# A change to a kernel

A Trainium2 kernel in raw Bass. Each change is traced through the code before it is run; then its result is given, and at the end why.

## The inputs

From the reference program:

~~~python
D_MODEL = 1024
BATCH = 1
SEQ = 512
DEPTH = 2
CHUNK = 64
N_MIXERS = 2
POOL_WINDOWS = (2, 4, 8, 16)
N_POOL_GROUPS = len(POOL_WINDOWS)
POOL_GROUP_DIM = D_MODEL // N_POOL_GROUPS
SGU_BLOCK = 128
SGU_GROUPS = 4
SGU_DIM = D_MODEL
SGU_GROUP_DIM = SGU_DIM // SGU_GROUPS
N_MEM = 256
MEM_HEADS = 4
MEM_HEAD_DIM = D_MODEL // MEM_HEADS
D_FF = 4 * D_MODEL
EPS = 1e-6
N_A_LAYERS = (DEPTH + 1) // 2
N_B_LAYERS = DEPTH // 2
kernel_name = "hybrid_pool_sgu_memory_trunk"
_drawn_inputs = setup_inputs
def setup_inputs(seed: int = 0) -> dict:
    key = jax.random.key(seed)
    ks = jax.random.split(key, 24)
    f32 = jnp.float32
    def nrm(k, shape, scale):
        return jax.random.normal(k, shape, f32) * scale
    def gain(k, shape):
        return 1.0 + 0.05 * jax.random.normal(k, shape, f32)
    out_scale = 0.5
    return {
        "x": jax.random.normal(ks[0], (BATCH, SEQ, D_MODEL), f32),
        "mem": jax.random.normal(ks[1], (BATCH, N_MEM, D_MODEL), f32),
        "norm_mix_g": gain(ks[2], (DEPTH, D_MODEL)),
        "norm_mem_g": gain(ks[3], (DEPTH, D_MODEL)),
        "norm_memkv_g": gain(ks[4], (DEPTH, D_MODEL)),
        "norm_ffn_g": gain(ks[5], (DEPTH, D_MODEL)),
        "final_norm_g": gain(ks[6], (D_MODEL,)),
        "pool_w": nrm(ks[7], (N_A_LAYERS, N_POOL_GROUPS, POOL_GROUP_DIM, POOL_GROUP_DIM), POOL_GROUP_DIM ** -0.5),
        "pool_scale": 0.5 + 0.05 * jax.random.normal(ks[8], (N_A_LAYERS, D_MODEL), f32),
        "sgu_w_in": nrm(ks[9], (N_B_LAYERS, D_MODEL, 2 * SGU_DIM), D_MODEL ** -0.5),
        "sgu_ln_g": gain(ks[10], (N_B_LAYERS, SGU_DIM)),
        "sgu_ln_b": nrm(ks[11], (N_B_LAYERS, SGU_DIM), 0.02),
        "sgu_w_s": nrm(ks[12], (N_B_LAYERS, SGU_GROUPS, SGU_BLOCK, SGU_BLOCK), 0.5 * SGU_BLOCK ** -0.5),
        "sgu_b_s": gain(ks[13], (N_B_LAYERS, SGU_GROUPS, SGU_BLOCK)),
        "sgu_w_out": nrm(ks[14], (N_B_LAYERS, SGU_DIM, D_MODEL), out_scale * SGU_DIM ** -0.5),
        "mem_w_q": nrm(ks[15], (DEPTH, D_MODEL, D_MODEL), D_MODEL ** -0.5),
        "mem_w_kv": nrm(ks[16], (DEPTH, D_MODEL, 2 * D_MODEL), D_MODEL ** -0.5),
        "mem_w_o": nrm(ks[17], (DEPTH, D_MODEL, D_MODEL), out_scale * D_MODEL ** -0.5),
        "ffn_w1": nrm(ks[18], (DEPTH, D_MODEL, D_FF), D_MODEL ** -0.5),
        "ffn_w2": nrm(ks[19], (DEPTH, D_FF, D_MODEL), out_scale * D_FF ** -0.5),
    }
def setup_inputs(seed=0):
    import zlib
    import numpy as np
    out = dict(_drawn_inputs(seed))
    spreads = {}
    factors = {'norm_mem_g': 8.0, 'norm_memkv_g': 8.0, 'sgu_ln_g': 8.0, 'sgu_ln_b': 8.0, 'sgu_b_s': 4.402}
    for name, (base, spread) in spreads.items():
        noise = np.random.default_rng([zlib.crc32(name.encode()), seed]).standard_normal(out[name].shape)
        drawn = base * np.exp(spread * noise) if base else spread * noise
        out[name] = __import__('jax').numpy.asarray(drawn.astype(out[name].dtype))
    for name, factor in factors.items():
        out[name] = (out[name] * factor).astype(out[name].dtype)
    return out
~~~

## The kernel

This version passes the check below. Parts that the changes do not touch are left out, as marked.

~~~python
import numpy as np
import concourse.bass as bass
from concourse import mybir
F32 = mybir.dt.float32
F32R = mybir.dt.float32r
ALU = mybir.AluOpType
ACT = mybir.ActivationFunctionType
AX_X = mybir.AxisListType.X
P = 128
D = 1024
S = 512
NMEM = 256
# ... lines 13 to 16 left out
ST = S // P
NT = NMEM // P
FB = FF // D
EPS = 1e-6
# ... lines 21 to 24 left out
RING = 4
AHEAD = RING - 1
BANKS = 8
# ... lines 28 to 54 left out
STAGE = {"P1": ("sum", 0), "P5": ("sum", 1), "P6": ("sum", 2), "P4": ("sum", 3), "P3": ("22", 0), "P7": ("22", 1),
         "P2": ("21", 0)}
SUM_BUFFER = {"sum": 0, "22": 2, "21": 4}
ADDS = {"P1": ("sum", "12"), "P5": ("sum", "22"), "P3": ("22", "12"), "P6": ("sum", "21")}
REFILLS = {"P2": "21", "P7": "22", "P4": "11"}
PAIR_X, PAIR_A, PAIR_Y, PAIR_E = 0, 2, 4, 6
ROWS_PAIR = {"P1": PAIR_X, "P6": PAIR_X, "P7": PAIR_X, "P4": PAIR_X, "P2": PAIR_Y, "P5": PAIR_Y, "P3": PAIR_Y}
UPS_PAIR = {"P1": PAIR_A, "P6": PAIR_A, "P7": PAIR_A, "P4": PAIR_A, "P2": PAIR_E, "P5": PAIR_E, "P3": PAIR_E}
ROWS_PART = {"P1": (0, 0), "P2": (0, 0), "P5": (1, 1), "P3": (0, 1), "P6": (0, 1), "P7": (1, 1), "P4": (1, 0)}
# ... lines 64 to 66 left out
def rows_pair(b, p):
    if b < FB - 1:
        return ROWS_PAIR[p]
    return {PAIR_X: PAIR_E, PAIR_Y: PAIR_A if p == "P2" else PAIR_Y}[ROWS_PAIR[p]]
def ups_pair(b, p):
    return PAIR_X if b == 0 and p in ("P5", "P3") else UPS_PAIR[p]
def slot_of(b, p):
    return LAST_SLOTS[p] if b == FB - 1 else (len(ORDER) * b + ORDER.index(p)) % 3
# ... lines 75 to 81 left out
    at, base = 0, {}
# ... lines 83 to 87 left out
    at, raw, table = 0, 0, []
# ... lines 89 to 97 left out
class Numbers:
    def __init__(self):
        self.bank = {}
# ... lines 101 to 104 left out
        self.ready = {}
# ... lines 106 to 115 left out
    def add(self, key, *kinds, at=None):
        maps = {"bank": self.bank, "ready": self.ready, "hi": self.hi, "lo": self.lo, "z": self.z}
        for kind in kinds:
            if kind == "bank":
                p = self.next if at is None else at
                if at is None:
                    self.next = (p + 1) % BANKS
                self.phys[key], self.prev[key] = p, self.user.get(p, -1) + 1
                self.user[p] = self.count["bank"]
            maps[kind][key] = self.count[kind]
            self.count[kind] += 1
# ... lines 127 to 167 left out
        for part in range(2):
# ... lines 169 to 191 left out
        self.tiles("sp", 8, "bank", "ready", "z", "hi", "lo")
# ... lines 193 to 204 left out
    def attention_and_mlp(self, l):
# ... lines 206 to 208 left out
        for h in range(HEADS + 2):
# ... lines 210 to 212 left out
            if last:
                first = self.phys[f"pv{l}{h - 3}", 0] + 2
# ... lines 215 to 225 left out
                self.tiles(f"s{l}{h - 1}", 2, "bank", "ready")
# ... lines 227 to 239 left out
    def mlp_order(self, l):
        base, xs, f = self.chunk[f"f{l}"], f"xs{l}", f"f{l}"
        self.entry[l] = {at: max(self.user.get(at, -1), self.user.get(at + 1, -1)) + 1
                         for at in (PAIR_X, PAIR_A, PAIR_Y, PAIR_E)}
        self.add(f"stat_ffn{l}", "bank", at=PAIR_Y)
        for j, step in enumerate(MLP_STEPS):
            if (l,) + step == (1, "U", 0, "P3", 1):
                for n in range(4):
                    self.add(("xy", n), "ready")
            if (l,) + step == (1, "U", 0, "P6", 0):
                for n in range(4, 8):
                    self.add(("xy", n), "ready")
            if (l,) + step == (0, "D", FB - 1, "P4", 1):
                for m in range(4, 8):
# ... lines 254 to 259 stand in the diff
        for p in ("P1", "P7", "P2", "P5", "P3", "P6", "P4"):
            self.add((xs, p), "hi", "lo")
# ... lines 262 to 274 left out
def trunk_kernel(nc, x_t, x_rows, mem_t, weights, up_d, down_d, gains_d, ws_t, bs_d, lng_d, lnb_d, ident_d, band_d, last_gain_d, out):
    C = chunk_bases()
    N = Numbers()
# ... lines 278 to 280 left out
    def at(offset, name, shape, dt=F32):
        return nc.alloc_sbuf_tensor_at(name, shape, dt, offset=offset)
    def region(nbytes):
        here = place[0]
        place[0] += nbytes + (-nbytes) % 64
        return here
    KB = 1024
# ... lines 288 to 292 left out
    out_rows = at(a_off, "out_rows", [P, ST, D])
# ... lines 294 to 297 left out
    y_rows = at(b_off + tile_bytes, "y_rows", [P, ST, D])
# ... lines 299 to 301 left out
    w_hi = at(region(RING * 4 * KB), "w_hi", [P, RING, 1024], F32R)
    w_lo = at(region(RING * 4 * KB), "w_lo", [P, RING, 1024], F32R)
# ... lines 304 to 325 left out
    last_gain = at(q_off, "last_gain", [P, D])
# ... lines 327 to 334 left out
    sq = at(sq_off, "sq", [P, 2, S])
# ... lines 336 to 343 left out
          "P4": quarter_tiles(p_off, "xs_a22")}
    slots = [quarter_tiles(b_off, "slot_0"), quarter_tiles(b_off + 8 * KB, "slot_1"), quarter_tiles(p_off + 8 * KB, "slot_2")]
# ... lines 346 to 362 left out
    eps = at(region(64), "eps", [P, 1])
# ... lines 364 to 366 left out
    root_0 = at(region(64), "root_0", [P, ST])
    root_t = at(region(64), "root_t", [P, ST])
    sd_mem = at(region(64), "sd_mem", [P, NT])
    first_root = at(region(64), "first_root", [P, 1])
# ... lines 371 to 375 left out
    r_sum = at(region(64), "r_sum", [P, ST])
    bn = at(region(ST * 2 * 6 * 4), "bn", [P, ST, 2, 6])
# ... lines 378 to 385 stand in the diff
    r2 = at(region(64), "r2", [P, ST])
    negative_r2 = at(region(64), "negative_r2", [P, ST])
    assert place[0] <= nc.sbuf_usable_end, (place[0], nc.sbuf_usable_end)
    psum = nc.alloc_psum_tensor("psum", [P, BANKS, S], F32)
    def sem(name):
        return nc.alloc_semaphore(name)
    w_loaded = [sem(f"w_loaded{i}") for i in range(RING)]
# ... lines 393 to 402 left out
    out_stored = sem("out_stored")
    whi_ready = sem("whi_ready")
    wlo_ready = sem("wlo_ready")
    psum_ready = sem("psum_ready")
# ... lines 407 to 420 left out
    root_step = sem("root_step")
# ... lines 422 to 431 left out
    sdln_ready = sem("sdln_ready")
    norm_ready = sem("norm_ready")
# ... lines 434 to 443 stand in the diff
    last_added = [sem(f"last_added{i}") for i in range(2)]
    up_loaded = [sem(f"up_loaded{i}") for i in range(6)]
# ... lines 446 to 459 left out
    rows_read = sem("rows_read")
    staged_ready = sem("staged_ready")
    rows_added = [sem(f"rows_added{i}") for i in range(len(STAGED))]
    tile_ready = sem("tile_ready")
# ... lines 464 to 469 stand in the diff
    def row_gain(c):
        for name, first, l in (("k0", 0, 0), ("v0", 0, 0), ("v0b", 4, 0), ("k1", 0, 1), ("v1", 0, 1)):
            n = dict(PARTS)[name]
            if C[name] <= c < C[name] + n:
                return gain(f"kv{l}", c - C[name] + first)
        return 1.0
    def bank(key):
        return psum[:, N.phys[key], :]
    def pair(at):
        return psum[:, at:at + 2, :]
    def wide(tile):
        return tile[:].rearrange("p (b m) n -> p b (m n)", b=2)
    def step(l, kind, b, p, h):
        return C[f"f{l}"] + STEP_AT[kind, b, p, h]
# ... lines 484 to 490 left out
    def buffer(kind, b, i):
# ... lines 492 to 495 left out
        return up_22[:, i - 2, :] if i // 2 == 1 else w_raw[:, (first_raw(0) + (i if i < 2 else i - 2)) % RING, :]
# ... lines 497 to 504 left out
    def s_count(l, b, i):
        return 4 * (FB * l + b) + i
# ... lines 507 to 512 stand in the diff
        return y_rows[:, 2 * i:2 * i + 2, COLS[j]]
    assert first_raw(0) % RING == first_raw(1) % RING
    with nc.Block() as block:
        @block.sync
        def _(sp):
            def load(c, slot):
                sp.dma_start(w_raw[:, slot, :], weights[c]).then_inc(w_loaded[slot], 16)
            def quarter(l, kind, b, name, half):
                i = SUM_BUFFER["sum" if name == "11" else name] + half
                source, loaded = (up_d, up_loaded) if kind == "U" else (down_d, quarter_loaded)
                sp.dma_start(buffer(kind, b, i), source[FB * l + b, 2 * QUARTERS.index(name) + half]).then_inc(loaded[i], 16)
            def refill(l, kind, b, p):
                for half in range(2):
                    sp.wait_ge(wlo_ready, step(l, kind, b, p, half) + 1)
                    quarter(l, kind, b + 1, REFILLS[p], half)
            def mem_piece(i):
                k = slice(*MEM_PIECES[i])
                sp.dma_start(mem0_raw[:, k, :], mem_t[:, k, :]).then_inc(mem_loaded[i], 16)
            def x_half(half):
                k = slice(KT // 2 * half, KT // 2 * (half + 1))
                sp.dma_start(x[:, k, :], x_t[:, k, :]).then_inc(x_loaded[half], 16)
            def rows_half(half):
                t = slice(ST // 2 * half, ST // 2 * (half + 1))
                sp.dma_start(x_tok[:, t, :], x_rows[:, t, :]).then_inc(rows_loaded[half], 16)
            def next_load(r):
                sp.wait_ge(wlo_ready, N.split[r - RING] + 1)
# ... lines 539 to 564 left out
            def mlp_loads(l):
# ... lines 566 to 592 left out
                for half in range(2):
                    sp.wait_ge(wlo_ready, step(l, "U", FB - 1, "P7", half) + 1)
# ... lines 595 to 599 left out
            sp.wait_ge(psum_ready, N.ready["f0", "U", FB - 1, "P7", 1] + 1)
            for half in range(2):
                sp.wait_ge(x_stored[half], 16)
            sp.dma_start(x_back[:], x_saved).then_inc(x_back_loaded, 16)
            r = first_raw(0)
            for i, p in enumerate(("P4", "P2")):
                for half in range(2):
                    sp.wait_ge(wlo_ready, step(0, "U", FB - 1, p, half) + 1)
                    load(r + 2 * i + half, (r + 2 * i + half) % RING)
            for r in range(first_raw(0) + RING, first_raw(1)):
# ... lines 610 to 620 stand in the diff
            def hi_weights(c):
                if c >= CHUNKS:
                    return
                slot, r = c % RING, N.raw[c]
                if c >= RING:
                    act.wait_ge(psum_ready, N.used[c - RING] + 1)
                act.wait_ge(w_loaded[r % RING], 16 * (r // RING + 1))
                act.activation(w_hi[:, slot, :], w_raw[:, r % RING, :], ACT.Copy, scale=row_gain(c)).then_inc(whi_ready, 1)
            def hi_quarter(c):
                l, kind, b, p, half = mlp_step(c)
                part, added = STAGE[p]
                i = SUM_BUFFER[part] + half
                loaded, adds = (up_loaded, up_added) if kind == "U" else (quarter_loaded, quarter_added)
                act.wait_ge(psum_ready, N.used[c - RING] + 1)
# ... lines 635 to 644 left out
                act.activation(w_hi[:, c % RING, :], buffer(kind, b, i), ACT.Copy).then_inc(whi_ready, 1)
# ... lines 646 to 677 left out
            def row_squares(t):
# ... lines 679 to 681 left out
                squares = (z, sq)[t % 2]
                act.activation(squares[:].rearrange("p a s -> p (a s)"), x_tok[:, t, :], ACT.Square,
                               accum_out=ssq_tok[:, t:t + 1]).then_inc(rowstat_ready, 1)
# ... lines 685 to 787 left out
            def mlp(l):
                def ahead(kind, b, p, half):
                    hi_ahead(l, kind, b, p, half)
# ... lines 791 to 807 left out
                        act.activation(tile[:], tile[:], ACT.Relu, scale=1.0 if ready == "P2" else -1.0).then_inc(relu_ready, 1)
# ... lines 809 to 951 left out
                if l:
                    act.dma_start(last_gain[:], last_gain_d.partition_broadcast(P)).then_inc(gain_loaded, 16)
# ... lines 954 to 958 left out
                operand(b, "P7", a21, summed=4)
                ahead("D", b, "P6", 0)
# ... lines 961 to 966 stand in the diff
            def last_rows():
# ... lines 968 to 979 stand in the diff
                act.wait_ge(rows_read, read_count(1, b, "P6"))
                for t in range(2):
                    squares(t, 1)
                act.wait_ge(rows_read, read_count(1, b, "P2"))
# ... lines 984 to 1008 stand in the diff
                hi_residual_tile(("xt", m), "mix1", m)
                act.activation(row_sq[:, m, :], x[:, m, :], ACT.Square).then_inc(squares_ready, 1)
# ... lines 1011 to 1021 left out
            for i in range(8):
# ... lines 1023 to 1029 left out
                if i % 4 == 3:
                    for t in range(ST):
# ... lines 1032 to 1034 left out
                        act.activation(v_raw[:, t, i // 4 * 512:i // 4 * 512 + 512], bank(("sv", r)), ACT.Gelu_apprx_tanh,
                                       scale=r_tok[:, t:t + 1]).then_inc(gelu_ready, 1)
# ... lines 1037 to 1077 left out
        def _(dve):
# ... lines 1079 to 1110 left out
            root_steps = [0]
            def reciprocal_root(out_ap, sd_ap, value, nt, ready):
                def step(ins):
                    root_steps[0] += 1
                    ins.then_inc(root_step, 1)
                    dve.wait_ge(root_step, root_steps[0])
                r0, t = root_0[:, 0:nt], root_t[:, 0:nt]
                step(dve.reciprocal(r0, sd_ap))
                step(dve.tensor_tensor(t, r0, r0, ALU.mult))
                step(dve.tensor_tensor(t, t, value, ALU.mult))
                step(dve.tensor_scalar(t, t, -0.5, 1.5, ALU.mult, ALU.add))
                dve.tensor_tensor(out_ap, r0, t, ALU.mult).then_inc(ready, 1)
# ... lines 1123 to 1229 left out
            for n in range(8):
                cols = slice(n % 2 * 512, n % 2 * 512 + 512)
# ... lines 1232 to 1254 left out
            def attention(l, stat):
# ... lines 1256 to 1267 left out
                def softmax(h):
# ... lines 1269 to 1278 left out
                    dve.reciprocal(r_sum[:], row_sum[:]).then_inc(rsum_ready, 1)
                    dve.wait_ge(rsum_ready, n + 1)
                    for t in range(ST):
                        ins = dve.tensor_scalar(probs[:, t, :], probs[:, t, :], r_sum[:, t:t + 1], None, ALU.mult)
                        if t % 2:
                            ins.then_inc(taken, 1)
# ... lines 1285 to 1300 left out
                for m in range(8):
                    add_residual(f"o{l}", m)
                    lo_any(C[f"o{l}"] + m + AHEAD)
                    if m == 3:
                        lo(N.hi[f"xs{l}", "P1"], xs["P1"][1][:], xg[:, 0:4, TOK[0]], xs["P1"][0][:]).then_inc(lo_ready, 1)
# ... lines 1306 to 1315 stand in the diff
                def x_part(p, src):
                    lo(N.hi[f"xs{l}", p], xs[p][1][:], src, xs[p][0][:]).then_inc(lo_ready, 1)
# ... lines 1318 to 1341 left out
                def operand(b, p, src):
                    hi_part, lo_part = slots[slot_of(b, p)]
                    lo(N.hi[f"f{l}", b, p], lo_part[:], src[:], hi_part[:]).then_inc(lo_ready, 1)
# ... lines 1345 to 1355 left out
                def last_sum_s4(b):
                    part_done(b, "P2")
                    dve.wait_ge(s_step, s_count(l, b, 2))
                    dve.scalar_tensor_tensor(out=a12[:], in0=a12[:], scalar=-1.0, in1=last_s2[:], op0=ALU.mult,
# ... lines 1360 to 1363 left out
                def sum_s2(b):
                    part_done(b, "P1")
                    dve.wait_ge(s_step, s_count(l, b, 2))
                    dve.scalar_tensor_tensor(out=a11[:], in0=s1[:], scalar=-1.0, in1=a11[:], op0=ALU.mult,
                                             op1=ALU.subtract).then_inc(s_step, 1)
                def sum_s4(b):
                    part_done(b, "P2")
# ... lines 1371 to 1377 stand in the diff
                        dve.wait_ge(rows_added[0], 16 * (l + 1))
                    elif before in READS[b][:READS[b].index(p)]:
                        dve.wait_ge(rows_read, read_count(l, b, before))
                    elif b:
                        dve.wait_ge(rows_read, read_count(l, b - 1, before))
# ... lines 1383 to 1389 stand in the diff
                            dve.wait_ge(psum_ready, N.ready[f"f{l}", "D", b, p, 1] + 1)
                        y = y_rows[:, 2 * i + t, COLS[j]]
                        if l == b == 0 and p in ("P1", "P5", "P3", "P4"):
                            dve.tensor_scalar(y, psum[:, rows_pair(b, p) + t, :], scale[:, 2 * i + t:2 * i + t + 1], None,
                                              ALU.mult).then_inc(rows_read, 1)
                            continue
                        dve.scalar_tensor_tensor(out=y, in0=psum[:, rows_pair(b, p) + t, :], scalar=scale[:, 2 * i + t:2 * i + t + 1],
                                                 in1=y, op0=ALU.mult, op1=ALU.add).then_inc(rows_read, 1)
                def row_scales():
                    key = f"stat_ffn{l}"
                    dve.wait_ge(sums_ready, stat)
                    dve.tensor_scalar(mean_sq[:], bank(key)[:, 0:ST], 1.0 / D, EPS, ALU.mult, ALU.add).then_inc(taken, 1)
                    dve.wait_ge(taken, N.bank[key] + 1)
                    dve.reciprocal(r2[:], mean_sq[:]).then_inc(r2_step, 1)
                    dve.wait_ge(r2_step, 2 * l + 1)
                    dve.tensor_scalar(negative_r2[:], r2[:], -1.0, None, ALU.mult).then_inc(r2_step, 1)
# ... lines 1406 to 1414 left out
                dve.scalar_tensor_tensor(out=xg[:, 0:4, TOK[0]], in0=xg[:, 0:4, TOK[1]], scalar=-1.0, in1=xg[:, 0:4, TOK[0]],
                                         op0=ALU.mult, op1=ALU.subtract).then_inc(xs_step, 1)
# ... lines 1417 to 1527 left out
                read(b - 1, "P4")
# ... lines 1529 to 1535 left out
                read(b, "P3")
                operand(b, "P7", a21)
                ahead("D", b, "P6", 0)
                ahead("D", b, "P6", 1)
                read(b, "P6")
# ... lines 1541 to 1552 stand in the diff
                    tile_added(4)
                    tile_added(5)
                    for m in (4, 5):
# ... lines 1556 to 1560 left out
                    read(b, "P4")
                    for m in (6, 7):
                        lo_residual("xg_sgu", "mix1", m)
# ... lines 1564 to 1600 stand in the diff
                lo_weights(C["sv"] + i + AHEAD)
                if i == 0:
                    for m in range(4):
# ... lines 1604 to 1680 left out
        def _(pool):
# ... lines 1682 to 1701 left out
            def add_quarters(l, kind, b, p):
                part, name = ADDS[p]
# ... lines 1704 to 1711 left out
            def add_staged(l, i):
                b, p = STAGED[i]
                part = ROWS_PART[p]
                pool.wait_ge(rows_read, read_count(l, FB - 2, "P7"))
                pool.wait_ge(staged_ready, 2 * l + 2)
                pool.dma_start(y_part(*part), staged[i][:], accum_op=ALU.add).then_inc(rows_added[i], 16)
# ... lines 1718 to 1741 left out
                    pool.tensor_tensor(ssq[:], ssq[:], row_sq[:, m, :], ALU.add).then_inc(ssq_step, 1)
            sum_squares(3)
            sum_squares(4, 0, KT - 1)
# ... lines 1745 to 1750 stand in the diff
                pe.matmul(out_ap, s_hi, m_lo, start=start, stop=False)
                pe.matmul(out_ap, s_hi, m_hi, start=False, stop=False)
                return pe.matmul(out_ap, s_lo, m_hi, start=False, stop=stop)
# ... lines 1754 to 1761 left out
            def ring(c):
                s = c % RING
                return w_hi[:, s, :].rearrange("p (k n) -> p k n", k=KT), w_lo[:, s, :].rearrange("p (k n) -> p k n", k=KT)
# ... lines 1765 to 1774 left out
            def gate_rows(half):
                for quarter in range(4):
# ... lines 1777 to 1780 left out
                    for t in range(ST):
# ... lines 1782 to 1784 left out
                        for j in range(2):
# ... lines 1786 to 1788 left out
                            tok = slice(t * P, (t + 1) * P)
# ... lines 1790 to 1813 left out
            def kv_chunk(c, name, k, m_hi, m_lo):
# ... lines 1815 to 1818 left out
                for r in (0, 2, 1, 3) if c == 0 else range(2 * NT):
# ... lines 1820 to 1824 left out
                    tok, cols = slice(r // 2 * P, r // 2 * P + P), slice(r % 2 * 512, r % 2 * 512 + 512)
# ... lines 1826 to 1870 left out
            for part in range(2):
                kv_chunk(C["v0b"] + part, "v0", 4 + part, mem0_hi, mem0_lo)
                for t in range(ST):
                    for m in range(4 * part, 4 * part + 4):
# ... lines 1875 to 1883 left out
                        to = bank(key)[:, t * P:t * P + n]
                        pe.matmul(to, y_lo[:, t, dims], band_hi[:, g, min(t, 1), 0:n], start=(t == 0), stop=False,
                                  skip_group_check=True)
                        last = pe.matmul(to, y_hi[:, t, dims], band_hi[:, g, min(t, 1), 0:n], start=False, stop=(t == ST - 1),
                                         skip_group_check=True)
                        if t == 0:
                            pe.matmul(bank(key)[:, 0:PAD], y_hi[:, 0, dims], edge_lo[:, g, :], start=False, stop=False,
                                      skip_group_check=True)
# ... lines 1892 to 1895 left out
            def attention(l, stat, norm):
# ... lines 1897 to 1901 left out
                def scores(h):
                    wait_split((f"q{l}", 2 * h + 1))
                    for t in range(ST):
# ... lines 1905 to 1907 left out
                        tok = slice(t * P, (t + 1) * P)
# ... lines 1909 to 1923 left out
                def values(h):
                    for j in range(2):
                        key = (f"pv{l}{h}", j)
                        wait_bank(key)
                        cols = slice((2 * h + j) * P, (2 * h + j + 1) * P)
# ... lines 1929 to 1970 left out
            def mlp(l, stat, norm):
                def up(b, p, half):
                    c = step(l, "U", b, p, half)
                    pe.wait_ge(wlo_ready, c + 1)
                    h, lw = (w[:, c % RING, :].rearrange("p (k n) -> p k n", k=4) for w in (w_hi, w_lo))
                    x_hi, x_lo = xs[p]
                    fresh = p in ("P1", "P2", "P5")
                    for m in range(2):
                        to = psum[:, ups_pair(b, p) + half, m * NMEM:(m + 1) * NMEM]
                        tile = slice(m * P, (m + 1) * P)
                        for k in range(4):
                            pe.matmul(to, h[:, k, tile], x_lo[:, k, :], start=fresh and m == k == 0, stop=False, skip_group_check=True)
# ... lines 1983 to 1988 stand in the diff
                    wait_split((f"f{l}", b, p))
                    s_hi, s_lo = slots[slot_of(b, p)]
                    for t in tiles:
                        if tile_waits is not None:
                            pe.wait_ge(waited, tile_waits[t])
                        tok = slice(t * P, (t + 1) * P)
                        for j in range(2):
                            k = 2 * kp + j
                            cols = COLS[j]
                            first = fresh and kp == j == 0
                            to = psum[:, rows_pair(b, p) + t, :]
                            pe.matmul(to, s_hi[:, k, tok], w_lo[:, c % RING, cols], start=first, stop=False, skip_group_check=True)
                            pe.matmul(to, s_hi[:, k, tok], w_hi[:, c % RING, cols], start=False, stop=False, skip_group_check=True)
                            last = pe.matmul(to, s_lo[:, k, tok], w_hi[:, c % RING, cols], start=False,
                                             stop=(kp == 1 and j == 1), skip_group_check=True)
                        if (b, t, kp) == (FB - 1, 0, 1) and p in ("P5", "P7"):
                            last.then_inc(tile_ready, 1)
                    return last
# ... lines 2007 to 2013 left out
                def read_done(b, p):
                    pe.wait_ge(rows_read, read_count(l, b, p))
# ... lines 2016 to 2021 left out
                def rows_from_tiles(first):
                    for n in range(first, first + 4):
                        if first:
                            pe.wait_ge(rows_taken, n - 3)
                        to = psum[:, (4, 5, 6, 7)[n % 4], :]
# ... lines 2027 to 2122 left out
                down(b, "P2", 0, fresh=True).then_inc(psum_ready, 1)
                read_done(b - 1, "P3")
                down_product(b, "P5", fresh=True)
                waits = [2 * l + t + 1 for t in range(2)]
                down(b, "P3", 0, tile_waits=waits, waited=staged_ready).then_inc(psum_ready, 1)
                down(b, "P3", 1).then_inc(psum_ready, 1)
                read_done(b, "P1")
                down_product(b, "P6")
                down(b, "P2", 1).then_inc(psum_ready, 1)
                read_done(b, "P6")
                down_product(b, "P7")
                waits = [read_count(l, b, "P7", t) for t in range(2)]
                if l == 0:
                    down(b, "P4", 0, tile_waits=waits).then_inc(psum_ready, 1)
                    read_done(b, "P7")
# ... lines 2138 to 2146 stand in the diff
                    for t in range(ST):
                        last = pe.transpose(bank(("xt", m))[:, t * P:(t + 1) * P], y_rows[:, t, m * P:(m + 1) * P], ident[:])
# ... lines 2149 to 2151 left out
            for quarter in gate_rows(0):
                if quarter == 0:
                    pe.wait_ge(rows_read, read_count(0, FB - 1, "P4"))
# ... lines 2155 to 2164 left out
            for m in range(8):
                wait_bank(("sp", m))
                cols = slice(m * P, (m + 1) * P)
# ... lines 2168 to 2238 left out
    out = nc.dram_tensor("out_rows", (ST, P, D), F32, kind="ExternalOutput").ap()
# ... lines 2240 to 2242 left out
~~~

## The check

Each version is built for the chip and then run in the instruction-level simulator with its race detector on. The run must end, and the outputs must be finite and agree with the reference within bounds. A version can fail by a data race, a semaphore race, a deadlock, NaN or inf, wrong values, a read of memory that it has not written, or a refusal by the build. The simulator fills memory that was never written with NaN and refuses most reads of bytes that still belong to an earlier tile.

## Change 1, to the kernel above

~~~diff
--- before.py
+++ after.py
@@ -254,6 +254,7 @@
                     self.add(("xt", m), "ready")
             if (l,) + step == (1, "D", FB - 1, "P4", 0):
                 self.add(("last", 0), "ready")
+                self.add(("last", 1), "ready")
                 continue
             self.add((f,) + step, "ready")
             self.used[base + j] = self.count["ready"] - 1
@@ -378,8 +379,9 @@
     mv = at(region(64), "mv", [P, ST, 2])
     sd_ln = at(region(64), "sd_ln", [P, ST])
     r_ln = at(region(64), "r_ln", [P, ST])
-    half_ssq = at(region(64), "half_ssq", [P, 2, ST])
-    last_bias = at(region(64), "last_bias", [P, ST])
+    half_ssq = at(region(64), "half_ssq", [P, 3, ST])
+    last_bias = at(region(64), "last_bias", [P, 2, ST])
+    last_sum = at(region(64), "last_sum", [P, ST])
     last_ms = at(region(64), "last_ms", [P, ST])
     last_sd = at(region(64), "last_sd", [P, ST])
     last_r = at(region(64), "last_r", [P, ST])
@@ -434,10 +436,9 @@
     affine_step = sem("affine_step")
     gated_ready = sem("gated_ready")
     masked = sem("masked")
-    out_ready = [sem(f"out_ready{i}") for i in range(4)]
+    out_ready = [sem(f"out_ready{i}") for i in range(3)]
     gain_loaded = sem("gain_loaded")
     lastsq_ready = sem("lastsq_ready")
-    scaled_ready = sem("scaled_ready")
     lastbias_ready = sem("lastbias_ready")
     quarter_loaded = [sem(f"quarter_loaded{i}") for i in range(6)]
     quarter_added = [sem(f"quarter_added{i}") for i in range(4)]
@@ -464,6 +465,11 @@
     lasty_ready = sem("lasty_ready")
     lastsd_ready = sem("lastsd_ready")
     lastr_ready = sem("lastr_ready")
+    rowsum_ready = sem("rowsum_ready")
+    first_roots = sem("first_roots")
+    rows_step = sem("rows_step")
+    first_r = sem("first_r")
+    scaled_half = sem("scaled_half")
     def gain(name, m):
         i = GAINS.index(name) * 8 + m
         return gains[:, i:i + 1]
@@ -507,6 +513,7 @@
     def read_count(l, b, p, t=1):
         before = sum(2 * len(READS[a]) for a in range(b)) + l * sum(2 * len(order) for order in READS.values())
         return before + 2 * READS[b].index(p) + t + 1
+    QUARTER_COLS = (slice(0, 256), slice(256, 512))
     TOK = (slice(0, NMEM), slice(NMEM, S))
     COLS = (slice(0, 512), slice(512, 1024))
     def y_part(i, j):
@@ -610,11 +617,14 @@
                 next_load(r)
             mlp_loads(1)
             for t in range(2):
-                sp.wait_ge(out_ready[(3, 0)[t]], 1)
-                sp.dma_start(out[1 - t], out_rows[:, 1 - t, :]).then_inc(out_stored, 16)
-            for t in range(2, ST):
-                sp.wait_ge(out_ready[1], t - 1)
-                sp.dma_start(out[t, :, COLS[0]], out_rows[:, t, COLS[0]]).then_inc(out_stored, 16)
+                sp.wait_ge(out_ready[0], t + 1)
+                sp.dma_start(out[t], out_rows[:, t, :]).then_inc(out_stored, 16)
+            sp.wait_ge(out_ready[1], 1)
+            sp.dma_start(out[2, :, COLS[0]], out_rows[:, 2, COLS[0]]).then_inc(out_stored, 16)
+            sp.wait_ge(out_ready[2], 1)
+            sp.dma_start(out[2, :, COLS[1]], out_rows[:, 2, COLS[1]]).then_inc(out_stored, 16)
+            sp.wait_ge(out_ready[1], 2)
+            sp.dma_start(out[3, :, COLS[0]], out_rows[:, 3, COLS[0]]).then_inc(out_stored, 16)
             sp.wait_ge(out_stored, 16 * (2 + 2 * 2))
         @block.scalar
         def _(act):
@@ -961,6 +971,8 @@
                 ahead("D", b, "P6", 1)
                 operand(b, "P4", a22, h=2)
                 ahead("D", b, "P2", 1)
+                if l:
+                    act.activation(first_root[:], eps[:], ACT.Sqrt)
                 ahead("D", b, "P7", 0)
                 if l == 0:
                     ahead("D", b, "P7", 1)
@@ -968,12 +980,15 @@
                 def squares(t, half):
                     act.activation(sq[:, t % 2, :], y_rows[:, t, COLS[half]], ACT.Square,
                                    accum_out=half_ssq[:, half, t:t + 1]).then_inc(lastsq_ready, 1)
+                def quarter_squares(i):
+                    act.activation(sq[:, 1, QUARTER_COLS[i]], y_rows[:, 3, QUARTER_COLS[i]], ACT.Square,
+                                   accum_out=half_ssq[:, (2, 0)[i], 3:4]).then_inc(lastsq_ready, 1)
                 def row_root(t):
-                    act.wait_ge(lastsq_ready, (3, 4, 7, 8)[t])
-                    act.activation(last_sd[:, t:t + 1], half_ssq[:, 0, t:t + 1], ACT.Sqrt, bias=last_bias[:, t:t + 1],
-                                   scale=1.0 / D).then_inc(lastsd_ready, 1)
+                    act.wait_ge(lastsq_ready, (7, 9)[t - 2])
+                    act.wait_ge(lastbias_ready, t - 1)
+                    act.activation(last_sd[:, t:t + 1], half_ssq[:, 0, t:t + 1], ACT.Sqrt, bias=last_bias[:, 0, t:t + 1],
+                                   scale=4.0 / D).then_inc(lastsd_ready, 1)
                 def scaled_out(t, cols, ready):
-                    act.wait_ge(lastr_ready, max(t, 1))
                     act.activation(out_rows[:, t, cols], out_rows[:, t, cols], ACT.Copy,
                                    scale=last_r[:, t:t + 1]).then_inc(ready, 1)
                 b = FB - 1
@@ -984,25 +999,35 @@
                 for t in range(2):
                     act.wait_ge(lastsq_ready, t + 1)
                     squares(t, 0)
-                act.wait_ge(rows_read, read_count(1, b, "P7"))
-                for t in range(2, ST):
-                    act.wait_ge(lastsq_ready, t + 1)
-                    squares(t, 1)
-                act.wait_ge(lastbias_ready, 1)
-                for t in range(2):
-                    row_root(t)
+                act.wait_ge(rowsum_ready, 1)
+                act.activation(last_sd[:, 0:2], last_sum[:, 0:2], ACT.Sqrt, bias=eps[:], scale=1.0 / D).then_inc(lastsd_ready, 1)
+                act.wait_ge(rows_read, read_count(1, b, "P7", 0))
+                act.wait_ge(lastsq_ready, 3)
+                squares(2, 1)
+                act.wait_ge(first_r, 1)
+                act.wait_ge(scaled_half, 2)
+                scaled_out(0, slice(0, 1024), out_ready[0])
+                act.wait_ge(rows_read, read_count(1, b, "P7", 1))
+                act.wait_ge(lastsq_ready, 4)
+                squares(3, 1)
+                act.wait_ge(scaled_half, 3)
+                scaled_out(1, slice(0, 1024), out_ready[0])
                 act.wait_ge(lasty_ready, 1)
+                act.wait_ge(lastsq_ready, 5)
                 squares(2, 0)
                 row_root(2)
-                act.wait_ge(scaled_ready, 3)
-                scaled_out(0, slice(0, 1024), out_ready[0])
                 act.wait_ge(lasty_ready, 2)
-                squares(3, 0)
+                act.wait_ge(lastsq_ready, 6)
+                quarter_squares(0)
+                act.wait_ge(lasty_ready, 3)
+                quarter_squares(1)
                 row_root(3)
+                act.wait_ge(scaled_half, 5)
                 for t in range(2, ST):
+                    act.wait_ge(lastr_ready, t - 1)
                     scaled_out(t, COLS[1], out_ready[2])
-                    act.wait_ge(out_ready[2], t - 1)
-                    act.dma_start(out[t, :, COLS[1]], out_rows[:, t, COLS[1]]).then_inc(out_stored, 16)
+                act.wait_ge(out_ready[2], 2)
+                act.dma_start(out[3, :, COLS[1]], out_rows[:, 3, COLS[1]]).then_inc(out_stored, 16)
             attention(0, 2)
             mlp(0)
             def gate_input(m):
@@ -1306,10 +1331,11 @@
                         dve.tensor_tensor(xs_s3[:], xg[:, 0:4, TOK[0]], xg[:, 0:4, TOK[1]], ALU.subtract).then_inc(xs_step, 1)
                         dve.wait_ge(xs_step, 4 * l + 1)
                         lo(N.hi[f"xs{l}", "P7"], xs["P7"][1][:], xs_s3[:], xs["P7"][0][:]).then_inc(lo_ready, 1)
-            def gained(i, j, after):
-                dve.wait_ge(rows_read, read_count(1, FB - 1, after))
-                dve.tensor_tensor(out_rows[:, 2 * i:2 * i + 2, COLS[j]], y_part(i, j),
-                                  last_gain[:, None, COLS[j]].broadcast_to([P, 2, 512]), ALU.mult).then_inc(scaled_ready, 1)
+            def gained(rows, j, after, t):
+                dve.wait_ge(rows_read, read_count(1, FB - 1, after, t))
+                n = rows.stop - rows.start
+                dve.tensor_tensor(out_rows[:, rows, COLS[j]], y_rows[:, rows, COLS[j]],
+                                  last_gain[:, None, COLS[j]].broadcast_to([P, n, 512]), ALU.mult).then_inc(scaled_half, 1)
             def mlp(l, stat, norm):
                 def ahead(kind, b, p, half):
                     lo_ahead(l, kind, b, p, half)
@@ -1371,7 +1397,7 @@
                     dve.wait_ge(s_step, s_count(l, b, 3))
                     dve.scalar_tensor_tensor(out=a12[:], in0=a12[:], scalar=-1.0, in1=a11[:], op0=ALU.mult,
                                              op1=ALU.subtract).then_inc(s_step, 1)
-                def read(b, p, tile_waits=False):
+                def read(b, p, tile_waits=False, tiles=(0, 1)):
                     i, j = ROWS_PART[p]
                     before = PART_BEFORE[p]
                     if (b, p) == (FB - 1, "P7"):
@@ -1383,7 +1409,7 @@
                     elif l:
                         dve.wait_ge(rows_taken, 8)
                     scale = r2 if p in ("P1", "P2", "P4") else negative_r2
-                    for t in range(2):
+                    for t in tiles:
                         if tile_waits and t == 0:
                             dve.wait_ge(tile_ready, 2 * l + ("P5", "P7").index(p) + 1)
                         else:
@@ -1541,12 +1567,18 @@
                 operand(b, "P4", a22)
                 ahead("D", b, "P2", 1)
                 read(b, "P2")
-                ahead("D", b, "P7", 0)
                 if l:
                     dve.wait_ge(gain_loaded, 16)
-                    gained(0, 1, "P6")
-                read(b, "P7", tile_waits=True)
+                    gained(slice(0, 2), 1, "P6", 1)
+                    gained(slice(0, 1), 0, "P2", 0)
+                    read(b, "P7", tile_waits=True, tiles=(0,))
+                    dve.wait_ge(lastsd_ready, 1)
+                    dve.reciprocal(root_0[:, 0:2], last_sd[:, 0:2]).then_inc(first_roots, 1)
+                    ahead("D", b, "P7", 0)
+                    read(b, "P7", tiles=(1,))
                 if l == 0:
+                    ahead("D", b, "P7", 0)
+                    read(b, "P7", tile_waits=True)
                     ahead("D", b, "P7", 1)
                     part_done(b, "P7")
                     dve.wait_ge(x_back_loaded, 16)
@@ -1564,37 +1596,40 @@
                     lo_weights(C["sv"] + 2)
             def last_rows():
                 b = FB - 1
-                def row_scale(first, n):
-                    rows = slice(first, first + n)
-                    for t in range(first, first + n):
-                        dve.wait_ge(lastsq_ready, (3, 4, 7, 8)[t])
-                        dve.tensor_scalar(last_ms[:, t:t + 1], half_ssq[:, 0, t:t + 1], 1.0 / D, last_bias[:, t:t + 1],
-                                          ALU.mult, ALU.add)
-                    dve.wait_ge(lastsd_ready, first + n)
-                    reciprocal_root(last_r[:, rows], last_sd[:, rows], last_ms[:, rows], n, lastr_ready)
-                def last_sum(t, ready):
-                    dve.wait_ge(psum_ready, ready + 1)
-                    dve.scalar_tensor_tensor(out=y_rows[:, t, COLS[0]], in0=psum[:, PAIR_E + t - 2, :], scalar=r2[:, t:t + 1],
-                                             in1=y_rows[:, t, COLS[0]], op0=ALU.mult, op1=ALU.add).then_inc(lasty_ready, 1)
-                def first_columns(t, n):
-                    dve.wait_ge(lastr_ready, n)
+                def row_scale(t):
+                    def step(ins):
+                        root_steps[0] += 1
+                        ins.then_inc(root_step, 1)
+                        dve.wait_ge(root_step, root_steps[0])
+                    one = slice(t, t + 1)
+                    dve.wait_ge(lastsq_ready, (7, 9)[t - 2])
+                    dve.wait_ge(lastbias_ready, t - 1)
+                    dve.tensor_scalar(last_ms[:, one], half_ssq[:, 0, one], -4.0 / D, last_bias[:, 1, one], ALU.mult, ALU.add)
+                    dve.wait_ge(lastsd_ready, t)
+                    step(dve.reciprocal(root_0[:, one], last_sd[:, one]))
+                    step(dve.scalar_tensor_tensor(out=root_t[:, one], in0=root_0[:, one], scalar=last_ms[:, one],
+                                                  in1=root_0[:, one], op0=ALU.mult, op1=ALU.mult))
+                    dve.scalar_tensor_tensor(out=last_r[:, one], in0=root_t[:, one], scalar=3.0, in1=root_0[:, one],
+                                             op0=ALU.add, op1=ALU.mult).then_inc(lastr_ready, 1)
+                def last_sum_of(t, cols, key):
+                    dve.wait_ge(psum_ready, N.ready[key] + 1)
+                    dve.scalar_tensor_tensor(out=y_rows[:, t, cols], in0=psum[:, PAIR_E + t - 2, cols], scalar=r2[:, t:t + 1],
+                                             in1=y_rows[:, t, cols], op0=ALU.mult, op1=ALU.add).then_inc(lasty_ready, 1)
+                def first_columns(t):
+                    dve.wait_ge(lastr_ready, t - 1)
+                    dve.wait_ge(lasty_ready, (1, 3)[t - 2])
                     dve.scalar_tensor_tensor(out=out_rows[:, t, COLS[0]], in0=y_rows[:, t, COLS[0]], scalar=last_r[:, t:t + 1],
                                              in1=last_gain[:, COLS[0]], op0=ALU.mult, op1=ALU.mult).then_inc(out_ready[1], 1)
-                gained(1, 1, "P7")
-                dve.wait_ge(lastsq_ready, 6)
-                dve.tensor_scalar(last_bias[:], half_ssq[:, 1, :], 1.0 / D, EPS, ALU.mult, ALU.add).then_inc(lastbias_ready, 1)
-                dve.wait_ge(lastbias_ready, 1)
-                gained(0, 0, "P2")
-                last_sum(2, N.ready["last", 0])
-                row_scale(0, 2)
-                dve.wait_ge(lastr_ready, 1)
-                dve.wait_ge(scaled_ready, 3)
-                dve.tensor_scalar(out_rows[:, 1, :], out_rows[:, 1, :], last_r[:, 1:2], None, ALU.mult).then_inc(out_ready[3], 1)
-                last_sum(3, N.ready["f1", "D", b, "P4", 1])
-                row_scale(2, 1)
-                first_columns(2, 2)
-                row_scale(3, 1)
-                first_columns(3, 3)
+                gained(slice(1, 2), 0, "P2", 1)
+                gained(slice(2, 3), 1, "P7", 0)
+                last_sum_of(2, COLS[0], ("last", 0))
+                gained(slice(3, 4), 1, "P7", 1)
+                last_sum_of(3, QUARTER_COLS[0], ("last", 1))
+                row_scale(2)
+                last_sum_of(3, QUARTER_COLS[1], ("f1", "D", b, "P4", 1))
+                first_columns(2)
+                row_scale(3)
+                first_columns(3)
             attention(0, 2)
             mlp(0, 3, 1)
             for i in range(8):
@@ -1745,6 +1780,32 @@
             add_quarters(1, "U", 0, "P1")
             sum_squares(4, KT - 1)
             mlp(1)
+            def row_bias(t):
+                one = slice(t, t + 1)
+                src = half_ssq[:, 1, one]
+                if t == 3:
+                    pool.wait_ge(lastsq_ready, 8)
+                    pool.tensor_tensor(last_sum[:, one], half_ssq[:, 1, one], half_ssq[:, 2, one], ALU.add).then_inc(rows_step, 1)
+                    pool.wait_ge(rows_step, 4)
+                    src = last_sum[:, one]
+                pool.tensor_scalar(last_bias[:, 1, one], src, -4.0 / D, -4.0 * EPS, ALU.mult, ALU.add)
+                pool.tensor_scalar(last_bias[:, 0, one], src, 4.0 / D, 4.0 * EPS, ALU.mult, ALU.add).then_inc(lastbias_ready, 1)
+            two, t = root_0[:, 0:2], root_t[:, 0:2]
+            pool.wait_ge(lastsq_ready, 4)
+            pool.tensor_tensor(last_sum[:, 0:2], half_ssq[:, 0, 0:2], half_ssq[:, 1, 0:2], ALU.add).then_inc(rowsum_ready, 1)
+            pool.wait_ge(rowsum_ready, 1)
+            pool.tensor_scalar(last_ms[:, 0:2], last_sum[:, 0:2], 1.0 / D, EPS, ALU.mult, ALU.add)
+            pool.wait_ge(first_roots, 1)
+            pool.tensor_tensor(t, two, two, ALU.mult).then_inc(rows_step, 1)
+            pool.wait_ge(rows_step, 1)
+            pool.tensor_tensor(t, t, last_ms[:, 0:2], ALU.mult).then_inc(rows_step, 1)
+            pool.wait_ge(rows_step, 2)
+            pool.tensor_scalar(t, t, -0.5, 1.5, ALU.mult, ALU.add).then_inc(rows_step, 1)
+            pool.wait_ge(rows_step, 3)
+            pool.tensor_tensor(last_r[:, 0:2], two, t, ALU.mult).then_inc(first_r, 1)
+            pool.wait_ge(lastsq_ready, 5)
+            row_bias(2)
+            row_bias(3)
         @block.tensor
         def _(pe):
             def three(out_ap, s_hi, s_lo, m_hi, m_lo, start, stop):
@@ -1983,6 +2044,19 @@
                             pe.matmul(to, h[:, k, tile], x_hi[:, k, :], start=False, stop=False, skip_group_check=True)
                             last = pe.matmul(to, lw[:, k, tile], x_hi[:, k, :], start=False, stop=(k == 3), skip_group_check=True)
                     last.then_inc(psum_ready, 1)
+                def last_columns(part):
+                    b, t = FB - 1, 1
+                    s_hi, s_lo = slots[slot_of(b, "P4")]
+                    tok = slice(t * P, (t + 1) * P)
+                    to = psum[:, rows_pair(b, "P4") + t, QUARTER_COLS[part]]
+                    for k in range(4):
+                        c = step(l, "D", b, "P4", k // 2)
+                        cols = slice(k % 2 * 512 + part * 256, k % 2 * 512 + part * 256 + 256)
+                        pe.matmul(to, s_hi[:, k, tok], w_lo[:, c % RING, cols], start=False, stop=False, skip_group_check=True)
+                        pe.matmul(to, s_hi[:, k, tok], w_hi[:, c % RING, cols], start=False, stop=False, skip_group_check=True)
+                        last = pe.matmul(to, s_lo[:, k, tok], w_hi[:, c % RING, cols], start=False, stop=(k == 3),
+                                         skip_group_check=True)
+                    last.then_inc(psum_ready, 1)
                 def down(b, p, kp, fresh=False, tiles=(0, 1), tile_waits=None, waited=rows_read):
                     c = step(l, "D", b, p, kp)
                     pe.wait_ge(wlo_ready, c + 1)
@@ -2138,9 +2212,11 @@
                     tiles_from_rows(4)
                     down(b, "P4", 1).then_inc(psum_ready, 1)
                 else:
-                    for t in range(2):
-                        down(b, "P4", 0, tiles=(t,), tile_waits=waits)
-                        down(b, "P4", 1, tiles=(t,)).then_inc(psum_ready, 1)
+                    down(b, "P4", 0, tiles=(0,), tile_waits=waits)
+                    down(b, "P4", 1, tiles=(0,)).then_inc(psum_ready, 1)
+                    pe.wait_ge(rows_read, waits[1])
+                    for part in range(2):
+                        last_columns(part)
             def tiles_from_rows(first):
                 for m in range(first, first + 4):
                     wait_bank(("xt", m))
~~~

### Trace

1. The diff, hunk by hunk.
- Numbers: `("last", 1)` is added to the `ready` count at step (1,"D",FB-1,"P4",0).
- Buffers: `half_ssq` [P,3,ST], `last_bias` [P,2,ST], new `last_sum`.
- Semaphores: three `out_ready`; `scaled_ready` is gone; `rowsum_ready`, `first_roots`, `rows_step`, `first_r`, `scaled_half` are new. `QUARTER_COLS` is new.
- sync: output stores are reordered.
- ACT: a `first_root` Sqrt, `quarter_squares`, a reordered tail.
- DVE: `gained` by rows, `read` by tiles, a new tail with `last_sum_of`.
- pool: `row_bias` and a root refinement for rows 0 and 1.
- PE: `last_columns(part)` computes tile 1 of P4 in two column halves.

2. Ready numbers. PE finishes P4 tile 0 with `down(b, "P4", 1, tiles=(0,)).then_inc(psum_ready, 1)`, matching ("last",0). `last_columns(0)` then increments for ("last",1), and `last_columns(1)` for ("f1","D",b,"P4",1). Three increments meet three numbers in that order. The `continue` skips only the entry for P4 half 0, which already had none. Closed.

3. `last_columns` indices. For k = 0,1,2,3, `c` is the P4 step of half 0,0,1,1. For part 1 the columns are 256:512, 768:1024, 256:512, 768:1024. `down` uses COLS[j] with k=2*kp+j, so these are the upper halves of the same slices. The `wlo_ready` waits for both steps were met in tile 0's two `down` calls. Destination: `rows_pair(FB-1,"P4")` maps PAIR_X to PAIR_E = 6, so t=1 is bank 7, columns 0:256 and then 256:512. `start=False` keeps the P7 sum. `pe.wait_ge(rows_read, waits[1])` holds the writes until DVE has read P7 tile 1. Values are right.

4. Squares count. ACT increments `lastsq_ready` for (0,1),(1,1),(0,0),(1,0),(2,1),(3,1),(2,0),q0,q1: values 1 to 9. `sq[:,0]` is reused after waits 1, 3 and 5; `sq[:,1]` after 2, 4 and 6; the two quarters use different columns. `row_root` waits 7 and 9. q0 writes `half_ssq[:,2,3]` and q1 writes `half_ssq[:,0,3]`; pool waits 8 before adding slices 1 and 2. Every sum is written before its read.

5. The arithmetic. For rows 2 and 3, the Sqrt argument is 4*ms, with the eps term 4*EPS, so `root_0` = 1/(2 sd). `last_ms` = -4 ms, so `root_t` is -ms/sd². `(root_t + 3) * root_0` is r0 times (3 - ms/sd²), with r0 half of 1/sd: the Newton step. Rows 0 and 1 use the unscaled form with -0.5 and 1.5. Closed.

6. Pool's unmarked writes. `last_bias[:,1,one]` carries no increment, but the next pool instruction does. By the Trainium skill's GPSIMD reference, a core takes instruction N+1 only after its share of N, and completion needs all eight cores, so the marked completion covers the unmarked write. `last_ms[:,0:2]` is read two pool instructions later, after `rows_step` 2. DVE's own `last_ms` column is followed by a reciprocal whose `root_step` is awaited before it is read. Columns 0:2 of `root_0` and `root_t` belong to the early rows, and columns 2 and 3 to the late ones.

7. Could DVE's early wait `lastsd_ready` ≥ 1 deadlock? It stands before `ahead("D", b, "P7", 0)`, which splits a later weight chunk. ACT reaches its Sqrt through P6 and P2 reads already issued by DVE, and pool's `rowsum_ready` needs four squares of rows 0 and 1. Neither needs the delayed split. The P7 read of tile 0 waits `tile_ready` from PE's P7 product, which precedes P4 on PE. ACT's interior lines of `ahead` are left out; the printed order shows no cycle.

8. Output handshakes. `scaled_half` counts: rows 0:2 right = 1, row 0 left = 2, row 1 left = 3, row 2 right = 4, row 3 right = 5. ACT waits 2, 3 and 5. `out_ready[0]` reaches 2 from ACT, `[1]` reaches 2 from DVE, `[2]` reaches 2 from ACT. Stores: five on sync and one on ACT, 96 in all, equal to `16 * (2 + 2 * 2)`. The aliases of `out_rows` at `a_off` are left out; the earlier write of its row 0 and 1 left columns cannot be judged against them.

9. Buffer sizes. `half_ssq` is 48 bytes and `last_bias` 32 bytes, each in a 64-byte region. `last_sum` adds 64 bytes. Pool's new operands are all SBUF, so its exclusion from PSUM is not touched. DVE's `last_sum_of` has one PSUM input. All legal.

10. Bank 7 in the tail. PE issues
`for part in range(2): last_columns(part)` with no wait between the parts. After part 0 its last matmul raises ("last",1). DVE does
`last_sum_of(3, QUARTER_COLS[0], ("last", 1))`, which reads `psum[:, 7, 0:256]` on all 128 partitions once that value is met. Part 1 meanwhile writes `psum[:, 7, 256:512]`. Is there anything that holds part 1 until the DVE read ends, or the read until part 1 ends? `last_columns` has no `wait_ge`, and DVE waits for the second part only in the following call, through ("f1","D",b,"P4",1). Nothing orders the two.

11. Do disjoint columns save it? One PSUM bank is 2 KiB, 512 fp32, so both halves lie in the same bank, and both cover all four quadrants. The Trainium skill's PSUM page says that a TensorE write and a VectorE read of one bank × quadrant collide even at disjoint columns, and that guarding must be by bank and not by address. The replaced code gave each tile one increment after its whole bank was finished, so tile 0's bank 6 was read while PE worked in bank 7.

12. Do they overlap in practice? Part 1 is 12 matmuls of 256 columns, about 107 ns each warm, so about 1.3 µs. Part 0 takes as long, during which DVE does `last_sum_of(2)` and `gained(slice(3, 4), 1, ...)`, about 0.6 to 0.7 µs each. DVE then reaches the quarter read near the moment part 1 starts, so the read falls within part 1. Even a later DVE would not be ordered.

13. Other bank use: `last_sum_of(2)` reads bank 6, finished by tile 0; the read of P7 tile 1 from bank 7 is ordered by `waits[1]`. Only the quarter read of row 3 is exposed.

14. Weighing: counts, values, stores and waits close. The one fault found is the unordered DVE read of bank 7 against PE's writes to the other half of the same bank, on every schedule unordered and on the estimated one overlapping. The forecast is a PSUM bank conflict, in the data-race class, at the end of layer 1.

Verdict before the run: it fails with a data race (chance of passing: 14 in 100).

### Result

The version failed with a data race.

~~~text
PsumBankConflict: PSUM bank conflict (core 0): DVE READ(psum) and the earlier PE WRITE(psum) both use PSUM bank 7, partitions 0-31, and nothing orders them: the earlier instruction is PE instruction #6519 and engine DVE is only synchronized with PE instructions through #6507.
Prior Instruction I-12393 :  PE Matmult out=[dt.float32@psum_set+3840:[[4096, 128], [1, 256]]] in=[dt.float32r@w_hi_63_set+1792:[[4096, 128], [1, 256]], dt.float32r@slot_0_lo_117_set+896:[[1024, 128], [1, 128]]] start_tensor_calc=False stop_tensor_calc=True tile_size=(128, 128) tile_position=(0, 0)  update:S[psum_ready]++1
Current Instruction I-4441 : DVE TensorScalarPtr wait:S[psum_ready]>=426 out=[dt.float32@y_rows_58_set+3072:[[4096, 128], [1, 256]]] in=[dt.float32@psum_set+3584:[[4096, 128], [1, 256]], dt.float32@r2_163_set+3:[[4, 128], [1, 1]], dt.float32@y_rows_58_set+3072:[[4096, 128], [1, 256]]] op0=AluOpType.mult reverse0=False op1=AluOpType.add reverse1=False apply_transpose=False is_tensor_scalar_addr=False is_scalar_tensor_tensor=True is_tensor_tensor_scan=False negate_second_output=False  update:S[lasty_ready]++1
~~~

## Trying a fix

Step 10 found it. PE #6519, I-12393, writes psum offset 3840, the last columns of bank 7, while DVE's I-4441 reads offset 3584, knowing PE only through #6507 (psum_ready 426). The second last_columns must wait for that read, which raises lasty_ready to 2.

~~~diff
--- before.py
+++ after.py
@@ -2217,4 +2217,6 @@
                     pe.wait_ge(rows_read, waits[1])
                     for part in range(2):
+                        if part:
+                            pe.wait_ge(lasty_ready, 2)
                         last_columns(part)
             def tiles_from_rows(first):
~~~

DVE raises lasty_ready once for row 2 and once for the first quarter of row 3, so 2 orders part 1 after both reads. Both need only P7 reads, tile 0 and part 0, so no cycle appears. The third increment follows psum_ready of part 1. The later DVE read waits for all PE writes. What remains is a fault in the tail hidden so far, such as an alias of out_rows whose lines are left out. Chance of passing: 87 in 100.

The patched version passed the check.

The run confirms the missing order and passes the tail behind it, which the forecast held open; the patched version was not run on a chip. The wait cures the fault: part 1 starts only once DVE's first quarter read has ended. It gives up the overlap of that read with part 1, while row 3 is still summed in two quarters. No other printed place needs the same mending.

## Why change 1 failed

The rule that decides the case is in the message and on the Trainium skill's PSUM page: guard PSUM by bank × quadrant, disjoint columns included. In the earlier kernel each tile raised `psum_ready` only after its own whole bank, so bank 6 was read while PE wrote bank 7. A chip would be harmed wherever the accesses overlap: the page measures `PSUM_COLLISION` and mostly wrong reads (this kernel not run).

The trace in hindsight. The forecast was right. Step 10 decided it, by finding no wait between the parts, and step 11 supplied the bank rule. Step 6 says `last_ms[:,0:2]` is read "after `rows_step` 2". The reading instruction `pool.tensor_tensor(t, t, last_ms[:, 0:2], ALU.mult)` follows `pool.wait_ge(rows_step, 1)` and itself raises the count to 2; the conclusion stands. Step 12's durations are estimates, and its matmul rate is a bf16 figure applied to float32r; the message needs only the missing order. Steps 7 and 8 left `ahead`'s inner lines and the aliases of `out_rows` open; the patched version keeps those lines and passed, which makes a fault there unlikely.

To carry over. When a matmul result is split into column parts with one semaphore increment each so that VectorE or ScalarE can start early, check that the part still being written lies in another PSUM bank than the part being read, or that a wait orders its matmuls and the read one after the other, because accesses at the same time to disjoint columns of one bank × quadrant still collide.
